# A change to a kernel

A Trainium2 kernel in raw Bass. Each change is traced through the code before it is run; then its result is given, and at the end why.

## The inputs

From the reference program:

~~~python
D_MODEL = 1024
BATCH = 1
SEQ = 512
DEPTH = 2
CHUNK = 64
N_A_LAYERS = DEPTH // 2
N_B_LAYERS = DEPTH - N_A_LAYERS
A_HEADS = 8
A_HEAD_K = 128
A_HEAD_V = 128
A_QK_WIDTH = A_HEADS * A_HEAD_K
A_V_WIDTH = A_HEADS * A_HEAD_V
A_CONV = 4
A_CONV_WIDTH = 2 * A_QK_WIDTH + A_V_WIDTH
A_IN_WIDTH = 2 * A_QK_WIDTH + 2 * A_V_WIDTH + 2 * A_HEADS
B_HEADS = 16
B_HEAD_DIM = 64
B_WIDTH = B_HEADS * B_HEAD_DIM
LEFT_CHUNKS = 8
BAND = (LEFT_CHUNKS + 1) * CHUNK
REL_CLIP = 256
FFN_DIM = 2816
FFN_CONV = 3
EPS = 1e-6
NEG_INF = -1e30
DEPTH_2 = 1
N_HEADS_SB = 8
HEAD_DIM_SB = 64
D_SB = N_HEADS_SB * HEAD_DIM_SB
N_GROUPS_SGU = 8
GROUP_DIM_SGU = 64
D_SGU = N_GROUPS_SGU * GROUP_DIM_SGU
SGU_CHUNK = 128
Q_BLOCK = 128
IN_WIDTHS = (D_SB, D_SB, D_SB, D_SB, D_SGU, D_SGU, D_SGU, D_MODEL, D_MODEL)
D_IN = 4 * D_SB + 3 * D_SGU + 2 * D_MODEL
_drawn_inputs = setup_inputs
def setup_inputs(seed=0):
    out = dict(first_inputs(seed))
    for name, value in second_inputs(seed + 1).items():
        if name != "x":
            out[name + "_2"] = value
    return out
def setup_inputs(seed=0):
    import zlib
    import numpy as np
    out = dict(_drawn_inputs(seed))
    spreads = {}
    factors = {'a_out_norm': 4.032,
     'kv_norm': 8.0,
     'b_norm': 8.0,
     'b_rel_bias': 5.647,
     'f_norm': 2.693,
     'f_conv_b': 5.509,
     'sgu_ln_g_2': 3.434,
     'sgu_ln_b_2': 3.077,
     'b_spatial_2': 2.938}
    for name, (base, spread) in spreads.items():
        noise = np.random.default_rng([zlib.crc32(name.encode()), seed]).standard_normal(out[name].shape)
        drawn = base * np.exp(spread * noise) if base else spread * noise
        out[name] = __import__('jax').numpy.asarray(drawn.astype(out[name].dtype))
    for name, factor in factors.items():
        out[name] = (out[name] * factor).astype(out[name].dtype)
    return out
~~~

## The kernel

This version passes the check below. Parts that the changes do not touch are left out, as marked.

~~~python
from contextlib import ExitStack
import concourse.bass as bass
from concourse import mybir
F32 = mybir.dt.float32
F32R = mybir.dt.float32r
ALU = mybir.AluOpType
ACT = mybir.ActivationFunctionType
AX_X = mybir.AxisListType.X
P = 128
S = 512
D = 1024
KD = D // P
# ... lines 13 to 17 left out
PAIRS = 8
SBP = 4
# ... lines 20 to 40 left out
FROM_ONE_DVE = ("gy_ready", "mg_lo_ready", "mg_ready", "mixed_read", "ob_lo_ready", "sk_o_ready")
# ... lines 42 to 46 left out
def at(steps, name):
    return steps.index(name) + 1
# ... lines 49 to 64 left out
        which = 0 if kc == 8 else 1
# ... lines 66 to 72 left out
def build(nc, xT, w8, w11, w_gates, consts, vecs, a_log, dt_bias, rel_flip, ln_gb, w_spat, b_spat, outT,
          last_stage="out"):
    st = plan()
    stages = ORDER[:ORDER.index(last_stage) + 1]
    ctx = ExitStack()
    with ctx:
# ... lines 79 to 101 left out
        def ev(name):
            if name not in made:
                made[name] = ctx.enter_context(nc.semaphore(name))
            return made[name]
# ... lines 106 to 175 left out
        ext = r.sb("ext", [2 * PAIRS, EXT])
        relf = r.sb("relf", [2 * PAIRS, 513])
# ... lines 178 to 181 left out
        ob_hi = r.sb("ob_hi", [P, PAIRS, S], F32R)
        ob_lo = r.sb("ob_lo", [P, PAIRS, S], F32R)
# ... lines 184 to 193 left out
        at_vs = r.sb("at_vs", [P, NC, 2, 2, 64], F32R)
        at_o = r.sb("at_o", [P, S])
# ... lines 196 to 230 left out
        acc = ctx.enter_context(nc.psum_tensor("acc", [P, 3, S], F32))
# ... lines 232 to 234 left out
        pd = ctx.enter_context(nc.psum_tensor("pd", [P, S], F32))
        ext_dram = nc.dram_tensor("ext_dram", [2 * PAIRS, EXT], F32, kind="Internal").ap()
        bias_dram = nc.dram_tensor("bias_dram", [2 * PAIRS, P, S], F32, kind="Internal").ap()
# ... lines 238 to 243 left out
        acc_done, acc_free = ev("acc_done"), ev("acc_free")
# ... lines 245 to 250 left out
        for name, after in zip(stages, stages[1:]):
# ... lines 252 to 255 left out
        def bank(s, j):
            if s is st["stick_z"] and j >= 2:
                return [acc[:, 2, :], pa[:, 0, :]][j - 2]
            return acc[:, j % s.slots, :]
# ... lines 260 to 263 left out
        def chunks(ap):
            return ap.rearrange("p (t q) -> p t q", t=NC)
# ... lines 266 to 281 left out
        def _(sp):
            def load_x(n):
                part = slice(X_PARTS[n], X_PARTS[n + 1])
# ... lines 285 to 288 left out
            for name in stages:
# ... lines 290 to 314 left out
                if name == "attn":
# ... lines 316 to 318 left out
                    def double_k(i, e):
                        if (i, e) > (0, 0):
                            sp.wait_ge(ev("k_doubled"), 16 * (2 * i + e))
                        sp.wait_ge(ev("kq_lo_ready"), 4 * i + 2 * e + 1)
                        own, other = slice(64 * e, 64 * e + 64), slice(64 - 64 * e, P - 64 * e)
                        sp.dma_start(at_ks[other, e, :, :].bitcast(F32), at_ks[own, e, :, :].bitcast(F32)).then_inc(ev("k_doubled"), 16)
# ... lines 325 to 333 left out
                    for i in range(PAIRS - 1):
                        if i + 3 < PAIRS:
                            load_tile(i + 3, 0)
                        if i == PAIRS - 2 and "b_out" in stages:
# ... lines 338 to 341 left out
                        if i + 3 < PAIRS:
# ... lines 343 to 346 left out
                if name == "b_out":
                    sp.wait_ge(ev("ob_lo_ready"), PAIRS + 1)
# ... lines 349 to 360 left out
        def _(pool):
# ... lines 362 to 378 left out
            pool.dma_start(bias_dram, bass.AP(ext_dram.tensor, P - 1, [[EXT, 2 * PAIRS], [-1, P], [1, S]])
# ... lines 380 to 382 left out
            pool.dma_start(bias_dram[:, 0:64, S - 64:S].rearrange("h p x -> p h x"),
                           negs[:].unsqueeze(1).to_broadcast([64, 2 * PAIRS, 64])).then_inc(ev("bias_table"), 16)
# ... lines 385 to 388 left out
            if "attn" in stages:
                pool.wait_ge(ev("bias_table"), 48)
                pool.wait_ge(acc_free, st["attn"].first)
                for n in range(2 * PAIRS):
# ... lines 393 to 397 left out
            if "stick" in stages:
                pool.wait_ge(acc_free, st["stick_z"].first)
                moved = ((slice(0, LAST), slice(0, LAST)), (slice(LAST, LAST + 1), slice(P - 1, P)), (slice(LAST + 1, P), slice(LAST, P - 1)))
                for to, of in moved:
                    pool.dma_start(order[to, 0:3, :], consts[of, C_SUF:C_NEGD + 1:2, :]).then_inc(ev("tables_landed"), 16)
                for e in range(2):
                    other = slice(64 - 64 * e, P - 64 * e)
# ... lines 405 to 431 left out
        def _(pe):
# ... lines 433 to 469 left out
            def norm(n):
                pe.wait_ge(ev("ssq_added"), KD * (n + 1))
                mm(pd[:], ones, ssq[:], start=True, stop=True).then_inc(ev("norm_sum"), 1)
# ... lines 473 to 477 left out
            for n in range(WAKING):
                mm(pd[:], rr[:, 0, :], rr[:].rearrange("p t q -> p (t q)"), start=True, stop=True)
            s = st["delta"]
            for k in range(KD + 3):
                if k < KD:
# ... lines 483 to 485 left out
                    mm(acc[:, 2, :], wg_hi[:, k, :], xhi[:, k, :], start=(k == 0), stop=False)
                    mm(acc[:, 2, :], wg_hi[:, k, :], xlo[:, k, :], start=False, stop=False)
                    m = mm(acc[:, 2, :], wg_lo[:, k, :], xhi[:, k, :], start=False, stop=(k == KD - 1))
# ... lines 489 to 542 left out
            def levels(i, last):
# ... lines 544 to 546 left out
                for n in range(NL):
# ... lines 548 to 565 left out
                    for t in range(NC):
# ... lines 567 to 570 left out
                        else:
                            m = mm(pd[0:64, t * 64:t * 64 + 64], xm[:, t, 0:64], tt[:, t, 64:P], start=True, stop=True)
# ... lines 573 to 578 left out
            def delta(i, last, last_qkv=False):
# ... lines 580 to 591 left out
                for t in range(NC):
                    q = slice(t * P, t * P + P)
                    if t > 0:
                        pe.wait_ge(ev("state_ready"), i * (NC - 1) + t)
                        mm(pb[:, q], kn[:, q], state[:], start=True, stop=True).then_inc(ev("ks_done"), 1)
                        mm(acc[:, 2, q], state[:], qe[:, q], start=True, stop=False)
# ... lines 598 to 608 left out
                    if t < NC - 1:
                        mm(pd[:, q], kend[:, t, :], vn[:, t, :], start=True, stop=True).then_inc(ev("s_done"), 1)
                    m = mm(acc[:, 2, q], vn[:, t, :], gd[:, t, 1, :], start=(t == 0), stop=True)
# ... lines 612 to 620 left out
                mm(pd[:], ones, sq_o[:], start=True, stop=True).then_inc(ev("o_sums"), 1)
# ... lines 622 to 650 left out
            def ffn(layer, m, n):
# ... lines 652 to 657 left out
                    for j in range(s.n):
                        tile(s, i, j)
                s = st[f"down{layer}"]
                pe.wait_ge(acc_free, s.first - 1)
                with pe.Fori(0, s.bodies) as i:
                    for j in range(s.n):
                        pe.wait_ge(w_lo_ready, s.number(i, j) + 1)
                        if j < 2:
                            pe.wait_ge(ev("hid_lo_ready"), KF * layer + KH * (j + 1))
                        if j % 2 == 0:
                            pe.wait_ge(acc_free, s.number(i, j) - 2)
                        product(s, j, acc[:, j // 2, :], hid_hi, hid_lo, 0, KH, x_at=(j % 2) * KH,
                                first=0 if j % 2 == 0 else -1, last=KH - 1 if j % 2 else -1
                                ).then_inc(acc_done, 1)
            def pieces(s, i, done, upto, last_x=(xhi, xlo)):
                while done < upto:
                    j, k0 = done // KD, done % KD
                    k1 = min(KD, k0 + upto - done)
                    tile(s, i, j, *(last_x if j == 2 else (xhi, xlo)), k0=k0, k1=k1)
                    done += k1 - k0
            def attention(n):
                s = st["attn"]
                units = 8 * PAIRS
                opening(s, 2, 0)
                norm(n)
                pe.wait_ge(acc_free, s.first)
                opening(s, 3, 1, a=xq_hi, b=xq_lo)
                tile(s, 0, 2)
                def dense(done, upto):
                    while done < upto:
# ... lines 688 to 694 stand in the diff
                    o = st["b_out"]
                    for c in range(done, upto):
                        j, k = (c // (KD - 2), c % (KD - 2)) if c < 2 * (KD - 2) else (c - 2 * (KD - 2), KD - 2)
                        pe.wait_ge(ev("ob_lo_ready"), k + 2)
                        tile(o, 0, j, ob_hi, ob_lo, k0=k, k1=k + 1)
                whole, lead = 3 * KD * (PAIRS - 1), 3
                def fill(step, half):
                    done, upto = [min(whole, 3 * n + lead) for n in (step, step + 1)]
                    cut = min(whole, done + 2)
                    if done < whole:
                        dense(*((cut, upto) if half else (done, cut)))
                    elif half:
                        first = -(-(whole - lead) // 3)
                        next_dense(*((n - first) * 14 // (units + 3 - first) for n in (step, step + 1)))
                def turn_v(i):
                    pe.wait_ge(acc_free, s.number(i, 2) + 1)
                    for t in range(NC):
                        m = turn(acc[:, 2, t * P:t * P + P], at_v[:, t * P:t * P + P], ident)
                    m.then_inc(ev("at_v_turned"), 1)
                def scores(u):
                    i, e, b = u // 8, u % 8 // 4, u % 4
                    if b == 0:
                        pe.wait_ge(ev("kq_lo_ready"), 4 * i + 2 * e + 2)
                        pe.wait_ge(ev("k_doubled"), 16 * (2 * i + e + 1))
                    if u >= 2:
                        pe.wait_ge(ev("biased"), u - 1)
                    out, q = pa[:, u % 2, 0:(b + 1) * P], at_qs[:, e, b * P:b * P + P]
                    mm(out, q, at_ks[:, e, 0, 0:(b + 1) * P], start=True, stop=False)
                    mm(out, q, at_ks[:, e, 1, 0:(b + 1) * P], start=False, stop=True).then_inc(ev("scores_done"), 1)
                dense(0, lead)
                turn_v(0)
                scores(0)
                for step in range(units + 3):
                    if step + 1 < units:
                        scores(step + 1)
                    fill(step, 0)
                    if 2 <= step < units + 2:
                        u, b = step - 2, (step - 2) % 4
                        pe.wait_ge(ev("prob_ready"), u + 1)
                        if u >= 2:
                            pe.wait_ge(ev("pt_lo_ready"), u - 1)
                        for k in range(b + 1):
                            m = turn([pb, pc][u % 2][:, k * P:k * P + P], prob[:, u % 3, k * P:k * P + P], ident)
                        m.then_inc(ev("prob_turned"), 1)
                    fill(step, 1)
# ... lines 740 to 746 stand in the diff
                            v = at_vs[:, k, n % 2, :, :].rearrange("p a d -> p (a d)")
                            p = slice(4 * k, 3 * k + 4)
                            mm(pd[:, k * P:S], v, pt_hi[:, p, :].rearrange("p b q -> p (b q)"), start=(k == 0), stop=False)
                            m = mm(pd[:, k * P:S], v, pt_lo[:, p, :].rearrange("p b q -> p (b q)"), start=False, stop=(k == 3))
                        m.then_inc(ev("pv_done"), 1)
                    if step % 8 == 0 and 0 < step < units:
                        turn_v(step // 8)
            def stick():
                s = st["stick"]
                units = 8 * SBP
                pieces(s, 0, 0, 3 * KD)
                pe.wait_ge(ev("heads_zeroed"), 7)
                def dense(done, upto):
                    while done < upto:
                        i, j, k0 = 1 + done // (3 * KD), done % (3 * KD) // KD, done % KD
                        k1 = min(KD, k0 + upto - done)
                        if j == 1 and k0 == 0:
                            pe.wait_ge(ev("sk_vt_ready"), i)
                        if i < SBP:
                            tile(s, i, j, k0=k0, k1=k1)
                        else:
                            tile(st["sgu"], 0, j, k0=k0, k1=k1)
                        done += k1 - k0
                def upto(step):
                    whole = 3 * KD * (SBP - 1)
                    if 3 * (step + 2) <= whole:
                        return 3 * (step + 2)
                    first = whole // 3 - 2
                    return whole + (step - first) * 3 * KD // (units + 3 - first)
                def turn_v(i):
                    pe.wait_ge(acc_free, s.number(i, 1) + 1)
                    for t in range(NC):
                        m = turn(acc[:, 1, t * P:t * P + P], sk_v[:, t * P:t * P + P], ident)
# ... lines 780 to 783 left out
                for step in range(units + 4):
                    if step < units:
# ... lines 786 to 795 left out
                    if step >= 4:
# ... lines 797 to 802 left out
                        for c0, c1 in zip(cuts, cuts[1:]):
                            m = mm(pd[:, c0 * P:c1 * P], sk_vt[:, e, i % 2, k, :],
# ... lines 805 to 810 left out
                    if 2 <= step < units + 2:
# ... lines 812 to 818 left out
                    if step % 8 == 6 and step < units - 8:
# ... lines 820 to 844 left out
            def merge():
                s = st["merge"]
                def both_up(i, start=False):
                    pe.wait_ge(w_lo_ready, s.number(i, 2) + 1)
                    pe.wait_ge(acc_free, s.number(i, 2) - 2)
                    product(s, 2, acc[:, 2, :], ya_hi, ya_lo, 0, 4, last=3)
# ... lines 851 to 871 left out
            if "b_out" in stages:
                pe.wait_ge(ev("ob_lo_ready"), PAIRS + 1)
# ... lines 874 to 905 left out
        def _(act):
            A = nc.scalar.activation
            tables = nc.scalar.preload_act_table_set
            def cast(s, i, j):
                act.wait_ge(raw_landed[j], i * 16 + 16 * (s.landed[j] + 1))
                A(split(s, j, 0), raw(s, j), ACT.Copy).then_inc(w_hi_ready, 1)
# ... lines 912 to 924 left out
            def split_x(m, gain, hi, k):
                A(hi[:, k, :], h[:, k, :], ACT.Copy, scale=gain[:, k, :]).then_inc(ev("x_hi_ready"), 1)
# ... lines 927 to 935 left out
            def root(n):
                act.wait_ge(ev("norm_sum"), n + 1)
                A(rstd[:], pd[:], ACT.Ln, bias=eps_d, scale=1.0 / D).then_inc(ev("norm_ln"), 1)
# ... lines 939 to 945 left out
            for n, name in enumerate(FROM_ONE_ACT):
                A(begun[:, 8 + n:9 + n], eps_d, ACT.Copy).then_inc(ev(name), 1)
            s = st["delta"]
            act.wait_ge(ev("gains_landed"), 16)
            for k in range(KD):
                if k in X_PARTS:
                    act.wait_ge(ev(f"x_landed{X_PARTS.index(k)}"), 16)
# ... lines 953 to 956 left out
                if k == 0:
                    act.wait_ge(ev("wg_landed"), 16)
                    act.wait_ge(ev("zeroed"), 2)
                    A(wg_hi[:, :, 0:16], wg[:], ACT.Copy).then_inc(ev("wg_hi_ready"), 1)
# ... lines 961 to 968 left out
            def conv_newest(j, head, i):
                w = vec[:, V_ACONV + 32 * (j - 1):V_ACONV + 32 * j].rearrange("p (h t) -> p h t", t=4)
                act.wait_ge(acc_free, s.number(i, j) + 1)
                A(ys[:, j - 1, :], tmp[:, j % 2, :], ACT.Copy, scale=w[:, head, 3:4]).then_inc(ev("conv_newest"), 1)
            def silu(i, j):
# ... lines 974 to 978 left out
                A(kq[:, :, 1, :] if j == 1 else ys[:, j - 1, :], chunks(ys[:, 0, :]) if j == 1 else ys[:, j - 1, :], ACT.Silu
# ... lines 980 to 983 left out
            def square_q(i):
# ... lines 985 to 987 left out
                A(chunks(sq[:, 0, :]), kq[:, :, 1, :], ACT.Square, scale=EPS ** 0.5 * P).then_inc(ev("q_squared"), 1)
# ... lines 989 to 1018 left out
            def kend_of(i):
                act.wait_ge(ev("k_turned"), i + 1)
                for t in range(NC):
                    x = A(kend[:, t, :], pb[:, t * P:t * P + P], ACT.Copy, scale=kes[:, i, t:t + 1])
                x.then_inc(ev("kend_ready"), 1)
            def bv_of(i):
                act.wait_ge(ev("v_turned"), i + 1)
                for t in range(NC):
                    x = A(bv[:, t, :], pc[:, t * P:t * P + P], ACT.Copy, scale=beta[:, i, t:t + 1])
# ... lines 1028 to 1031 left out
            def delta(i, last, last_qkv=False):
# ... lines 1033 to 1051 left out
                def vn_of(t):
                    act.wait_ge(ev("v_done"), i * NC + (t + 1))
                    A(vn[:, t, :], pc[:, t * P:t * P + P], ACT.Copy).then_inc(ev("vn_ready"), 1)
# ... lines 1055 to 1068 left out
                A(sq_o[:], acc[:, 2, :], ACT.Square).then_inc(ev("o_squared"), 1)
                A(osb[:], acc[:, 2, :], ACT.Copy)
# ... lines 1071 to 1073 left out
                A(ro[:], pd[:], ACT.Ln, bias=eps_q, scale=1.0 / P).then_inc(ev("o_ln"), 1)
# ... lines 1075 to 1081 left out
                A(o_hi[:, i, :], oy[:], ACT.Copy).then_inc(ev("o_hi_ready"), 1)
# ... lines 1083 to 1120 left out
                                    act.wait_ge(ev("ssq2_added"), i * per + m)
                                A(tmp_more[:, 0, :], h[:, i * per + m, :], ACT.Square, scale=gains(G_FIN)[:, i * per + m, :]
                                  ).then_inc(ev("hg_squared"), 1)
                        if end:
                            cast_ahead(s, i, j, last)
                each(act, s.bodies, body)
            def ffn(layer, n, after, gain):
                s = st[f"up{layer}"]
                w = vec[:, V_FCONV + 132 * layer:V_FCONV + 132 * layer + 132].rearrange("p (g f t) -> p g f t", g=2, t=3)
                wb = vec[:, V_FBIAS + 44 * layer:V_FBIAS + 44 * layer + 44].rearrange("p (g f a) -> p g f a", g=2, a=1)
                tables("silu_and_others")
                def body(i, last):
                    for j in range(4):
                        f, g = i * 2 + j // 2, j % 2
                        cast_ahead(s, i, j, last)
                        act.wait_ge(acc_free, s.number(i, j) + 1)
                        A(fy[:, j, :], tmp[:, j % 2, :], ACT.Identity, scale=w[:, g, f, 2:3], bias=wb[:, g, f, :]
                          ).then_inc(ev("ffn_newest"), 1)
                        if g == 1:
                            act.wait_ge(ev("ffn_conv"), i * 4 + (2 * KF * layer + j))
                            A(fy[:, j - 1, :], fy[:, j - 1, :], ACT.Silu).then_inc(ev("gate_silu"), 1)
                            act.wait_ge(ev("hid_ready"), f + (KF * layer + 1))
                            A(hid_hi[:, f, :], fy[:, j, :], ACT.Copy).then_inc(ev("hid_hi_ready"), 1)
                each(act, s.bodies, body)
                residual(f"down{layer}", n, after, gain)
            def attention():
                s = st["attn"]
                units = 8 * PAIRS
                def head_hi(i, e, j):
                    own = slice(64 * e, 64 * e + 64)
                    act.wait_ge(acc_free, s.number(i, j) + 1)
# ... lines 1152 to 1164 stand in the diff
                head_hi(0, 0, 1)
# ... lines 1166 to 1182 stand in the diff
                        A(prob[:, u % 3, 0:w], prob[:, u % 3, 0:w], ACT.Exp, bias=nmax[:, u % 8:u % 8 + 1], scale=-1.0,
                          accum_out=psum_[:, u % 8:u % 8 + 1]).then_inc(ev("prob_exp"), 1)
                    if 1 <= step < units + 1:
                        u, w = step - 1, ((step - 1) % 4 + 1) * P
                        act.wait_ge(ev("prob_rsum"), u + 1)
                        A(prob[:, u % 3, 0:w], prob[:, u % 3, 0:w], ACT.Copy, scale=psum_[:, u % 8:u % 8 + 1]).then_inc(ev("prob_ready"), 1)
                    if 2 <= step < units + 2:
                        u, b = step - 2, (step - 2) % 4
                        act.wait_ge(ev("prob_turned"), u + 1)
# ... lines 1192 to 1204 stand in the diff
                        if r in (2, 5, 7) and i < PAIRS - 2:
                            cast_ahead(s, i + 1, (2, 5, 7).index(r), False)
                    if step == units - 12:
                        act.wait_ge(acc_done, s.number(PAIRS - 1, 0) + 1)
# ... lines 1209 to 1215 stand in the diff
            def stick():
                s = st["stick"]
                tables("natural_log_exp_and_others")
                for j in range(3):
                    cast_ahead(s, 0, j, False)
                act.wait_ge(ev("heads_zeroed"), 4)
                units = 8 * SBP
                def turned_v(i):
                    act.wait_ge(ev("sk_v_turned"), i + 1)
                    for e in range(2):
                        x = A(sk_vt[:, e, i % 2, :, 64 * e:64 * e + 64], chunks(acc[:, 1, :])[:, :, 64 * e:64 * e + 64], ACT.Copy)
                    x.then_inc(ev("sk_vt_ready"), 1)
                turned_v(0)
                for step in range(units + 5):
                    i, v = step // 8, step % 8
                    if step < units:
                        u, e, k = step, step % 2, 3 - step % 8 // 2
                        g = slice(SEG[k], SEG[k] + (4 - k) * P)
                        act.wait_ge(ev("logits_done"), u + 1)
                        A(zs[:, e, g], pa[:, u % 2, 0:(4 - k) * P], ACT.Copy).then_inc(ev("zs_ready"), 1)
                    if 1 <= step < units + 1:
                        u, e, k = step - 1, (step - 1) % 2, 3 - (step - 1) % 8 // 2
                        g = slice(SEG[k], SEG[k] + (4 - k) * P)
                        act.wait_ge(ev("z_abs"), u + 1)
                        A(sw[:, e, g], sw[:, e, g], ACT.Exp, scale=-1.0).then_inc(ev("z_exp"), 1)
                        act.wait_ge(ev("z_exp"), u + 1)
                        A(sw[:, e, g], sw[:, e, g], ACT.Ln, bias=1.0).then_inc(ev("z_ln"), 1)
                    if 3 <= step < units + 3:
                        u, e, k = step - 3, (step - 3) % 2, 3 - (step - 3) % 8 // 2
                        g = slice(SEG[k], SEG[k] + (4 - k) * P)
                        act.wait_ge(ev("dmasked"), u + 1)
                        A(sw[:, e, g], zs[:, e, g], ACT.Exp).then_inc(ev("sw_ready"), 1)
                    if i < SBP - 1 and v in (2, 5, 7):
                        if v == 7:
                            turned_v(i + 1)
                        cast_ahead(s, i + 1, (2, 5, 7).index(v), i + 1 == SBP - 1)
                    if step >= 12 and v == 4:
                        n = step // 8 - 1
                        act.wait_ge(ev("sk_o_ready"), n + 2)
                        A(ya_hi[:, n, :], sk_o[:], ACT.Copy).then_inc(ev("ya_hi_ready"), 1)
            def gating():
                s = st["sgu"]
                def body(i, last):
# ... lines 1259 to 1275 left out
                    A(yb_hi[:, i, :], gy[:], ACT.Copy).then_inc(ev("yb_hi_ready"), 1)
                each(act, GPP, body)
            def merge():
                s = st["merge"]
                tables("sigmoid_and_others")
                def body(i, last):
# ... lines 1282 to 1293 left out
                    A(mg_hi[:, i, :], mg[:, 0, :], ACT.Copy).then_inc(ev("mg_hi_ready"), 1)
# ... lines 1295 to 1315 left out
            if "stick" in stages:
                act.wait_ge(ev("norm_sum"), n + 1)
                A(rstd1, pd[:], ACT.Ln, bias=eps_d, scale=1.0 / D).then_inc(ev("norm_ln"), 1)
# ... lines 1319 to 1347 left out
        def _(dve):
# ... lines 1349 to 1351 left out
            def low(s, i, j):
                dve.wait_ge(w_hi_ready, s.number(i, j) + 1)
                tt_(split(s, j, 1), raw(s, j), split(s, j, 0).bitcast(F32), ALU.subtract).then_inc(w_lo_ready, 1)
            def low_ahead(s, i, j, last):
                if j + s.slots < s.n:
                    low(s, i, j + s.slots)
                elif not last:
                    low(s, i + 1, j + s.slots - s.n)
                elif s.follow:
                    low(s.follow, 0, j + s.slots - s.n)
# ... lines 1362 to 1365 left out
            def split_x(m, gain, hi, lo, k):
                dve.wait_ge(ev("x_hi_ready"), k + (KD * m + 1))
                stt(lo[:, k, :], h[:, k, :], gain[:, k, :], hi[:, k, :].bitcast(F32), ALU.mult, ALU.subtract
# ... lines 1369 to 1379 left out
            for k in range(KD):
                split_x(0, gains(G_A), xhi, xlo, k)
                if k == 0:
                    dve.wait_ge(ev("wg_hi_ready"), 1)
                    dve.wait_ge(ev("zeroed"), 3)
                    tt_(wg_lo[:, :, 0:16], wg[:], wg_hi[:, :, 0:16].bitcast(F32), ALU.subtract).then_inc(ev("wg_lo_ready"), 1)
# ... lines 1386 to 1394 left out
            def take(i, j):
                dve.wait_ge(acc_done, s.number(i, j) + 1)
                out = ys[:, 3, :] if j == 0 else tmp[:, j % 2, :]
                tt_(out, acc[:, j % 2, :], rstd[:], ALU.mult).then_inc(acc_free, 1)
# ... lines 1399 to 1410 left out
            tt_(sq[0:16, 0, :], acc[0:16, 2, :], rstd[0:16, :], ALU.mult).then_inc(ev("gate_dve"), 1)
            take(-1, 1)
# ... lines 1413 to 1435 left out
            tt_(flat(kes), pb[:, 32:64], flat(cc), ALU.subtract).then_inc(ev("gate_dve"), 1)
            conv_older(-1, 1, 0, (3,))
            take(-1, 2)
# ... lines 1439 to 1445 left out
            nc.vector.tensor_copy(ext[:, 0:255], relf[:, 0:1].to_broadcast([2 * PAIRS, 255])).then_inc(ev("ext_ready"), 1)
            nc.vector.tensor_copy(ext[:, 255:EXT], relf[:, 0:EXT - 255]).then_inc(ev("ext_ready"), 1)
            take(-1, 3)
            conv_older(-1, 3, 0)
            NL = len(LEVELS)
            def unit_qk(i):
# ... lines 1452 to 1455 left out
                tt_(kq[:, :, 0, :], chunks(kn[:]), chunks(brow[:]), ALU.mult).then_inc(ev("kb_ready"), 1)
            def exponent(i):
                dve.wait_ge(ev("rows_landed"), i * 32 + 32)
                for t in range(NC):
                    x = ts_(dec[:, t, :], crow[:, t * P:t * P + P], cc[:, i, t:t + 1], 0.0, ALU.subtract, ALU.min)
# ... lines 1461 to 1486 left out
            def decayed_q(i):
                dve.wait_ge(ev("qkv_silu"), i * 3 + 1)
                dve.wait_ge(ev("ecrow_ready"), i + 1)
                tt_(chunks(qe[:]), kq[:, :, 1, :], chunks(ecrow[:]), ALU.mult).then_inc(ev("qe_ready"), 1)
            def delta(i, last, last_qkv=False):
                def between(gap):
# ... lines 1493 to 1496 left out
                    if gap == 0:
                        take(i, 1)
# ... lines 1499 to 1502 left out
                    if gap == 5:
                        take(i, 2)
# ... lines 1505 to 1508 left out
                    if gap == 10:
                        take(i, 3)
                for n in range(NL):
                    dve.wait_ge(ev("x_done"), i * NL + (n + 1))
                    if n < NL - 2:
                        tt_(xm[:], chunks(pb[:]), over_chunks(cst[:, C_LEV + n, :]), ALU.mult).then_inc(ev("xm_ready"), 1)
# ... lines 1515 to 1523 left out
                    if n < NL - 2:
                        tt_(tn[:], tn[:], chunks(pc[:]), ALU.add).then_inc(ev("tn_ready"), 1)
# ... lines 1526 to 1532 left out
                    else:
                        x = pd[0:64, 0:4 * 64].rearrange("p (t c) -> p t c", t=NC)
# ... lines 1535 to 1538 left out
                for t in range(NC):
                    q = slice(t * P, t * P + P)
# ... lines 1541 to 1549 left out
                    if t < NC - 1:
                        dve.wait_ge(ev("s_done"), i * (NC - 1) + (t + 1))
                        if t == 0:
                            nc.vector.tensor_copy(state[:], pd[:, q]).then_inc(ev("state_ready"), 1)
                        else:
                            dve.wait_ge(ev("state_ready"), i * (NC - 1) + t)
                            stt(state[:], state[:], ecl[:, i, t:t + 1], pd[:, q], ALU.mult, ALU.add
# ... lines 1557 to 1569 left out
                if not last:
                    decayed_q(i + 1)
                    dve.wait_ge(ev("oy_ready"), i + 1)
                    take(i + 1, 0)
                dve.wait_ge(ev("bias_table"), 48)
                dve.wait_ge(ev("o_hi_ready"), i + 1)
                tt_(o_lo[:, i, :], oy[:], o_hi[:, i, :].bitcast(F32), ALU.subtract).then_inc(ev("o_lo_ready"), 1)
# ... lines 1577 to 1581 left out
            take(0, 0)
# ... lines 1583 to 1589 left out
            def residual(name, n, m_x=None, gain=None):
# ... lines 1591 to 1596 left out
                def body(i, last):
                    for j in range(s.n):
                        m = j if s.kc == KD else j // 2
                        if s.kc == KD or j % 2:
                            dve.wait_ge(acc_done, s.number(i, j) + 1)
                            tt_(h[:, i * per + m, :], h[:, i * per + m, :], acc[:, m % 2, :], ALU.add
                                ).then_inc(acc_free, 1 if s.kc == KD else 2)
                        end = last and j == s.n - 1
                        if not end:
                            low_ahead(s, i, j, last)
# ... lines 1607 to 1617 left out
                        if end:
                            low_ahead(s, i, j, last)
                each(dve, s.bodies, body)
            def ffn(layer, n, m_x, gain):
# ... lines 1622 to 1624 left out
                def body(i, last):
                    for j in range(4):
                        f, g = i * 2 + j // 2, j % 2
                        dve.wait_ge(acc_done, s.number(i, j) + 1)
                        tt_(tmp[:, j % 2, :], acc[:, j % 2, :], rstd[:], ALU.mult).then_inc(acc_free, 1)
                        low_ahead(s, i, j, last)
                        dve.wait_ge(ev("ffn_newest"), i * 4 + (2 * KF * layer + j + 1))
                        stt(fy[:, j, 1:S], tmp[:, j % 2, 0:S - 1], w[:, g, f, 1:2], fy[:, j, 1:S], ALU.mult, ALU.add
                            ).then_inc(ev("ffn_tap"), 1)
                        dve.wait_ge(ev("ffn_tap"), i * 4 + (2 * KF * layer + j + 1))
                        stt(fy[:, j, 2:S], tmp[:, j % 2, 0:S - 2], w[:, g, f, 0:1], fy[:, j, 2:S], ALU.mult, ALU.add
                            ).then_inc(ev("ffn_conv"), 1)
                        if g == 1:
                            dve.wait_ge(ev("gate_silu"), f + (KF * layer + 1))
                            dve.wait_ge(ev("ffn_conv"), i * 4 + (2 * KF * layer + j + 1))
                            tt_(fy[:, j, :], fy[:, j, :], fy[:, j - 1, :], ALU.mult).then_inc(ev("hid_ready"), 1)
                            dve.wait_ge(ev("hid_hi_ready"), f + (KF * layer + 1))
                            tt_(hid_lo[:, f, :], fy[:, j, :], hid_hi[:, f, :].bitcast(F32), ALU.subtract
                                ).then_inc(ev("hid_lo_ready"), 1)
                each(dve, s.bodies, body)
                residual(f"down{layer}", n, m_x, gain)
            def attention(n):
                s = st["attn"]
                units = 8 * PAIRS
                def take(i, j):
                    dve.wait_ge(acc_done, s.number(i, j) + 1)
                    if j == 1:
                        stt(at_q, acc[:, 1, :], 0.125, rstd[:], ALU.mult, ALU.mult).then_inc(acc_free, 1)
                    else:
                        tt_([at_k, None, at_v[:]][j], acc[:, j, :], rstd[:], ALU.mult).then_inc(acc_free, 1)
                def head_lo(i, e, j):
                    own, other = slice(64 * e, 64 * e + 64), slice(64 - 64 * e, P - 64 * e)
                    dve.wait_ge(acc_free, s.number(i, j) + 1)
# ... lines 1658 to 1667 stand in the diff
                head_lo(0, 0, 0)
                take(0, 1)
                low_ahead(s, 0, 1, False)
                head_lo(0, 0, 1)
                head_lo(0, 1, 0)
# ... lines 1673 to 1681 stand in the diff
                        if u % 4 == 0:
                            dve.wait_ge(ev("bias_landed"), 16 * (u // 4 + 1))
                        dve.wait_ge(ev("scores_done"), u + 1)
                        if u >= 3:
                            dve.wait_ge(ev("prob_turned"), u - 2)
                        nc.vector.tensor_tensor_reduce(prob[:, u % 3, 0:w], pa[:, u % 2, 0:w], bias[:, e, S - w:S], -1.0, TOP,
                                                       ALU.add, ALU.min, nmax[:, u % 8:u % 8 + 1]).then_inc(ev("biased"), 1)
                    if 1 <= step < units + 1:
                        u = step - 1
                        dve.wait_ge(ev("prob_exp"), u + 1)
                        nc.vector.reciprocal(psum_[:, u % 8:u % 8 + 1], psum_[:, u % 8:u % 8 + 1]).then_inc(ev("prob_rsum"), 1)
                    if 3 <= step < units + 3:
                        u, b = step - 3, (step - 3) % 4
# ... lines 1695 to 1726 stand in the diff
            def stick():
                s = st["stick"]
                def take(i, j):
                    dve.wait_ge(acc_done, s.number(i, j) + 1)
                    if j < 2:
                        out = chunks([sk_k[:, i % 2, :], sk_v[:]][j])
                        y, f = chunks(acc[:, j, :]), chunks(rstd[:])
                        tt_(out[:, :, 0:LAST], y[:, :, 0:LAST], f[:, :, 0:LAST], ALU.mult)
                        tt_(out[:, :, LAST:LAST + 1], y[:, :, P - 1:P], f[:, :, P - 1:P], ALU.mult)
                        tt_(out[:, :, LAST + 1:P], y[:, :, LAST:P - 1], f[:, :, LAST:P - 1], ALU.mult).then_inc(acc_free, 1)
                    else:
                        for e in range(2):
                            own = slice(64 * e, 64 * e + 64)
                            x = stt(sk_q[own, i % 2, e, :], acc[own, 2, :], 0.125, rstd[own, :], ALU.mult, ALU.mult)
                        x.then_inc(acc_free, 1)
                for j in range(3):
                    if j == 2:
                        dve.wait_ge(ev("heads_zeroed"), 7)
                    take(0, j)
                    low_ahead(s, 0, j, False)
                units = 8 * SBP
                for step in range(units + 5):
                    i, v = step // 8, step % 8
                    ahead = i < SBP - 1
                    if ahead and v == 7:
                        take(i + 1, 2)
                    if step < units:
                        u, e, k = step, step % 2, 3 - step % 8 // 2
                        g = slice(SEG[k], SEG[k] + (4 - k) * P)
                        dve.wait_ge(ev("zs_ready"), u + 1)
                        stt(sw[:, e, g], zs[:, e, g], -1.0, zs[:, e, g], ALU.mult, ALU.max).then_inc(ev("z_abs"), 1)
                    if 3 <= step < units + 3:
                        u, e, k = step - 3, (step - 3) % 2, 3 - (step - 3) % 8 // 2
                        g = slice(SEG[k], SEG[k] + (4 - k) * P)
                        dve.wait_ge(ev("suffix_done"), u + 1)
                        tt_(zs[:, e, g], zs[:, e, g], [pb, pc][u % 2][:, 0:(4 - k) * P], ALU.subtract
# ... lines 1763 to 1766 left out
                    if 1 <= step < units + 1:
                        u, e, k = step - 1, (step - 1) % 2, 3 - (step - 1) % 8 // 2
                        g = slice(SEG[k], SEG[k] + (4 - k) * P)
# ... lines 1770 to 1773 left out
                        if k < 3:
                            later = slice(SEG[k] + P, SEG[k] + (4 - k) * P)
# ... lines 1776 to 1778 left out
                    if ahead and v in (2, 5):
                        take(i + 1, v // 3)
                    if ahead and v in (3, 6):
                        low_ahead(s, i + 1, v // 3 - 1, i + 1 == SBP - 1)
                    if 0 < i < SBP and v == 0:
                        low_ahead(s, i, 2, i == SBP - 1)
                    if step >= 11 and v == 3:
                        n = step // 8 - 1
                        dve.wait_ge(ev("sk_o_done"), n + 1)
                        tt_(sk_o[:], pd[:], sk_z[:, n, :], ALU.mult).then_inc(ev("sk_o_ready"), 1)
                    if step >= 12 and v == 4:
                        n = step // 8 - 1
                        dve.wait_ge(ev("ya_hi_ready"), n + 1)
                        tt_(ya_lo[:, n, :], sk_o[:], ya_hi[:, n, :].bitcast(F32), ALU.subtract).then_inc(ev("ya_lo_ready"), 1)
            def gating():
                s = st["sgu"]
                def body(i, last):
                    for j in range(3):
                        dve.wait_ge(acc_done, s.number(i, j) + 1)
                        tt_([gv, gu, gz][j][:], acc[:, j, :], rstd[:], ALU.mult).then_inc(acc_free, 1)
                    for j in range(3):
                        low_ahead(s, i, j, last)
# ... lines 1801 to 1807 left out
                    tt_(xc[:], turned, mu[:].unsqueeze(2).to_broadcast(g8), ALU.subtract).then_inc(ev("vnorm_step"), 1)
# ... lines 1809 to 1825 left out
                    tt_(chunks(gy[:]), chunks(pc[:]), over_chunks(bsp[:, i, :]), ALU.add).then_inc(ev("mixed_read"), 1)
# ... lines 1827 to 1830 left out
                    tt_(yb_lo[:, i, :], gy[:], yb_hi[:, i, :].bitcast(F32), ALU.subtract).then_inc(ev("yb_lo_ready"), 1)
                each(dve, GPP, body)
            def merge():
                s = st["merge"]
                def body(i, last):
                    for j in range(2):
                        dve.wait_ge(acc_done, s.number(i, j) + 1)
                        tt_(ga[:, j, :], acc[:, j, :], rstd[:], ALU.mult).then_inc(acc_free, 1)
                        low_ahead(s, i, j, last)
# ... lines 1840 to 1843 left out
                    tt_(mg[:, 0, :], acc[:, 2, :], ga[:, 0, :], ALU.mult).then_inc(acc_free, 1)
# ... lines 1845 to 1849 left out
                    else:
                        low_ahead(s, i, 2, last)
                    dve.wait_ge(ev("mg_hi_ready"), i + 2)
                    dve.wait_ge(ev("mg_ready"), i + 2)
                    tt_(mg_lo[:, i, :], mg[:, 0, :], mg_hi[:, i, :].bitcast(F32), ALU.subtract).then_inc(ev("mg_lo_ready"), 1)
# ... lines 1855 to 1872 left out
            if "stick" in stages:
# ... lines 1874 to 1882 left out
                for j in range(4):
# ... lines 1884 to 1887 left out
                    if j < 2:
                        low_ahead(s, 0, j, True)
# ... lines 1890 to 1923 left out
def kernel(**inputs):
# ... lines 1925 to 1940 left out
    order.append(stack([kv[:PAIRS], kv[PAIRS:], q], 1).reshape(3 * PAIRS, P, KD, P))
# ... lines 1942 to 1985 left out
~~~

## The check

Each version is built for the chip and then run in the instruction-level simulator with its race detector on. The run must end, and the outputs must be finite and agree with the reference within bounds. A version can fail by a data race, a semaphore race, a deadlock, NaN or inf, wrong values, a read of memory that it has not written, or a refusal by the build. The simulator fills memory that was never written with NaN and refuses most reads of bytes that still belong to an earlier tile.

## Change 1, to the kernel above

~~~diff
--- before.py
+++ after.py
@@ -688,7 +688,7 @@
                         i, j, k0 = 1 + done // (3 * KD), done % (3 * KD) // KD, done % KD
                         k1 = min(KD, k0 + upto - done)
                         if j == 2 and k0 == 0:
-                            pe.wait_ge(ev("vt_lo_ready"), 2 * i)
+                            pe.wait_ge(ev("vt_lo_ready"), i)
                         tile(s, i, j, *((xq_hi, xq_lo) if j == 1 else (xhi, xlo)), k0=k0, k1=k1)
                         done += k1 - k0
                 def next_dense(done, upto):
@@ -740,7 +740,7 @@
                     if step >= 6 and step % 4 == 2:
                         n = (step - 6) // 4
                         pe.wait_ge(ev("pt_lo_ready"), 4 * n + 4)
-                        pe.wait_ge(ev("vt_lo_ready"), n + 1)
+                        pe.wait_ge(ev("vt_lo_ready"), n // 2 + 1)
                         if n > 0:
                             pe.wait_ge(ev("at_o_steps"), 2 * n)
                         for k in range(NC):
@@ -1152,13 +1152,11 @@
                     if i > 0:
                         act.wait_ge(ev("scores_done"), 8 * i + 4 * e - 4)
                     A([at_ks[own, e, 0, :], at_qs[own, e, :]][j], [at_k, at_q][j][own, :], ACT.Copy).then_inc(ev("kq_hi_ready"), 1)
-                def turned_v(i, e):
+                def turned_v(i):
                     act.wait_ge(ev("at_v_turned"), i + 1)
-                    if e > 0:
-                        act.wait_ge(ev("vt_lo_ready"), 2 * i + 1)
                     if i > 0:
-                        act.wait_ge(ev("pv_done"), 2 * i + e - 1)
-                    A(at_vs[:, :, e, 0, :], chunks(acc[:, 2, :])[:, :, 64 * e:64 * e + 64], ACT.Copy).then_inc(ev("vt_hi_ready"), 1)
+                        act.wait_ge(ev("pv_done"), 2 * i)
+                    A(at_vs[:, :, :, 0, :], chunks(acc[:, 2, :]).rearrange("p t (e d) -> p t e d", e=2), ACT.Copy).then_inc(ev("vt_hi_ready"), 1)
                 cast_ahead(s, 0, 0, False)
                 head_hi(0, 0, 0)
                 cast_ahead(s, 0, 1, False)
@@ -1166,17 +1164,9 @@
                 head_hi(0, 1, 0)
                 head_hi(0, 1, 1)
                 cast_ahead(s, 0, 2, False)
-                turned_v(0, 0)
-                turned_v(0, 1)
-                for step in range(units + 5):
+                turned_v(0)
+                for step in range(units + 6):
                     i, r = step // 8, step % 8
-                    if 7 <= step < units + 4 and step % 4 == 3:
-                        n = (step - 7) // 4
-                        own = slice(64 * (n % 2), 64 * (n % 2) + 64)
-                        act.wait_ge(ev("pv_done"), n + 1)
-                        if n >= 2:
-                            act.wait_ge(ev("ob_lo_ready"), n // 2 + 1)
-                        A(at_o[own, :], pd[64:P, :], ACT.Copy).then_inc(ev("at_o_steps"), 1)
                     if step < units:
                         u, w = step, (step % 4 + 1) * P
                         act.wait_ge(ev("biased"), u + 1)
@@ -1192,13 +1182,18 @@
                         if b == 0 and u > 0:
                             act.wait_ge(ev("pv_done"), u // 4)
                         A(turned(pt_hi, b), chunks([pb, pc][u % 2][:])[:, 0:b + 1, :], ACT.Copy).then_inc(ev("pt_hi_ready"), 1)
+                    if 7 <= step < units + 4 and step % 4 == 3:
+                        n = (step - 7) // 4
+                        own = slice(64 * (n % 2), 64 * (n % 2) + 64)
+                        act.wait_ge(ev("pv_done"), n + 1)
+                        if n >= 2:
+                            act.wait_ge(ev("ob_lo_ready"), n // 2 + 1)
+                        A(at_o[own, :], pd[64:P, :], ACT.Copy).then_inc(ev("at_o_steps"), 1)
                     if 0 < i < PAIRS:
                         if r in (0, 1):
                             head_hi(i, 1, r)
-                        if r == 1:
-                            turned_v(i, 0)
-                        if r == 3:
-                            turned_v(i, 1)
+                        if r == 2:
+                            turned_v(i)
                     if i < PAIRS - 1:
                         if r in (4, 5):
                             head_hi(i + 1, 0, r - 4)
@@ -1209,7 +1204,7 @@
                         cast(st["b_out"], 0, 0)
                     if step == units - 9:
                         open_stage("b_out", (1,))
-                    if step >= 11 and r == 3:
+                    if step >= 12 and r == 4:
                         n = step // 8 - 1
                         act.wait_ge(ev("at_o_steps"), 4 * n + 4)
                         A(ob_hi[:, n, :], at_o[:], ACT.Copy).then_inc(ev("ob_hi_ready"), 1)
@@ -1658,10 +1653,10 @@
                     dve.wait_ge(ev("kq_hi_ready"), 4 * i + 2 * e + j + 1)
                     hi, lo = [(at_ks[own, e, 0, :], at_ks[own, e, 1, :]), (at_qs[own, e, :], at_qs[other, e, :])][j]
                     tt_(lo, [at_k, at_q][j][own, :], hi.bitcast(F32), ALU.subtract).then_inc(ev("kq_lo_ready"), 1)
-                def turned_v(i, e):
-                    dve.wait_ge(ev("vt_hi_ready"), 2 * i + e + 1)
-                    tt_(at_vs[:, :, e, 1, :], chunks(acc[:, 2, :])[:, :, 64 * e:64 * e + 64], at_vs[:, :, e, 0, :].bitcast(F32),
-                        ALU.subtract).then_inc(ev("vt_lo_ready"), 1)
+                def turned_v(i):
+                    dve.wait_ge(ev("vt_hi_ready"), i + 1)
+                    tt_(at_vs[:, :, :, 1, :], chunks(acc[:, 2, :]).rearrange("p t (e d) -> p t e d", e=2),
+                        at_vs[:, :, :, 0, :].bitcast(F32), ALU.subtract).then_inc(ev("vt_lo_ready"), 1)
                 dve.wait_ge(ev("rstd_ready"), n)
                 take(0, 0)
                 low_ahead(s, 0, 0, False)
@@ -1673,9 +1668,8 @@
                 head_lo(0, 1, 1)
                 take(0, 2)
                 low_ahead(s, 0, 2, False)
-                turned_v(0, 0)
-                turned_v(0, 1)
-                for step in range(units + 5):
+                turned_v(0)
+                for step in range(units + 6):
                     i, r = step // 8, step % 8
                     if step < units:
                         u, e, w = step, step % 8 // 4, (step % 4 + 1) * P
@@ -1695,32 +1689,30 @@
                         dve.wait_ge(ev("pt_hi_ready"), u + 1)
                         tt_(turned(pt_lo, b), chunks([pb, pc][u % 2][:])[:, 0:b + 1, :], turned(pt_hi, b).bitcast(F32), ALU.subtract
                             ).then_inc(ev("pt_lo_ready"), 1)
-                    if 7 <= step < units + 4 and step % 4 == 3:
-                        n = (step - 7) // 4
+                    if i < PAIRS - 1:
+                        if r in (2, 5, 7):
+                            take(i + 1, (2, 5, 7).index(r))
+                        if r in (5, 6):
+                            head_lo(i + 1, 0, r - 5)
+                        if r in (3, 6) and i < PAIRS - 2:
+                            low_ahead(s, i + 1, r // 3 - 1, False)
+                    if 0 < i < PAIRS:
+                        if r in (1, 2):
+                            head_lo(i, 1, r - 1)
+                        if r == 3:
+                            turned_v(i)
+                        if r == 0 and i < PAIRS - 1:
+                            low_ahead(s, i, 2, False)
+                    if 8 <= step < units + 5 and step % 4 == 0:
+                        n = (step - 8) // 4
                         own = slice(64 * (n % 2), 64 * (n % 2) + 64)
                         dve.wait_ge(ev("at_o_steps"), 2 * n + 1)
                         tt_(at_o[own, :], pd[0:64, :], at_o[own, :], ALU.add).then_inc(ev("at_o_steps"), 1)
-                    if 0 < i < PAIRS:
-                        if r in (0, 1):
-                            head_lo(i, 1, r)
-                        if r == 1:
-                            turned_v(i, 0)
-                        if r == 3:
-                            turned_v(i, 1)
-                        if r == 0 and i < PAIRS - 1:
-                            low_ahead(s, i, 2, False)
-                    if i < PAIRS - 1:
-                        if r in (2, 5, 7):
-                            take(i + 1, (2, 5, 7).index(r))
-                        if r in (4, 5):
-                            head_lo(i + 1, 0, r - 4)
-                        if r in (3, 6) and i < PAIRS - 2:
-                            low_ahead(s, i + 1, r // 3 - 1, False)
                     if step == units - 11:
                         low(st["b_out"], 0, 0)
                     if step == units - 8:
                         open_stage("b_out", (1,))
-                    if step >= 12 and r == 4:
+                    if step >= 13 and r == 5:
                         n = step // 8 - 1
                         dve.wait_ge(ev("ob_hi_ready"), n + 1)
                         tt_(ob_lo[:, n, :], at_o[:], ob_hi[:, n, :].bitcast(F32), ALU.subtract).then_inc(ev("ob_lo_ready"), 1)
~~~

### Trace

1. The hunks, in order.
- PE `dense`: the guard before tile j=2 (bank `acc[:,2]`) goes from `vt_lo_ready` 2i to i.
- PE PV product: `vt_lo_ready` goes from n+1 to n//2+1.
- ACT `turned_v`: one copy for both heads, `acc[:,2]` into `at_vs[:,:,:,0,:]`, after `pv_done` 2i.
- ACT loop: a single prologue call and range `units+6`; the `at_o` copy moves behind the `pt_hi` copy; `turned_v(i)` sits at r=2; `ob_hi` moves to r=4.
- DVE `turned_v`: one subtract per pair, on `vt_hi_ready` i+1.
- DVE loop: range `units+6`; takes now precede the `head_lo` calls; `head_lo(i+1,0,·)` moves to r=5,6 and `head_lo(i,1,·)` to r=1,2; `turned_v(i)` at r=3; the `at_o` add moves to step 4n+8; `ob_lo` moves to r=5.

2. Are the merged operands legal and matched? `at_vs` is `[P, NC, 2, 2, 64]`, and PE reads `at_vs[:, k, n % 2, :, :]` as (hi/lo, d), so the dims are t, e, hi/lo, d. `at_vs[:, :, :, 0, :]` is [P,4,2,64] with element steps 256, 128, 1. The source `"p t (e d) -> p t e d"` is [P,4,2,64] over 512 contiguous PSUM words. Columns 64e..64e+63 go to head e, as before. Three free dims match the "three 3-D patterns" that the Trainium skill's DVE scalar-operand page gives `s3s3d3_tt`, with partitions separate; here t and e also fold into 8 steps of 128. The DVE subtract has one PSUM input and the other in SBUF, and both writers of `at_vs` write SBUF. Legal.

3. Do the new counts cover every read of `at_vs`? Each pair now adds 1 to `vt_lo_ready`. PV n belongs to pair n//2 and waits n//2+1: n=0 and 1 wait 1, n=7 waits 4, n=15 waits 8. Eight increments are produced (prologue plus i=1..7). Closed.

4. Can `turned_v(i)` overwrite values PE still needs? It waits `pv_done` 2i, meaning PVs 0..2i-1 are complete, both heads of pair i-1. For i=1 that is 2; for i=7, 14. DVE writes the low half only after `vt_hi_ready` i+1. Closed by `act.wait_ge(ev("pv_done"), 2 * i)`.

5. Is `acc[:,2]` protected? PE `turn_v(i)` waits `acc_free` for (i,2), then ACT waits `at_v_turned` i+1, and DVE waits ACT. ACT and DVE do not touch the bank together. The next projection tile (i,2) waits `vt_lo_ready` i, which covers pairs 0..i-1: i=1 waits 1, i=7 waits 7. After pair 7, PV 14 waits for 8 before PE leaves the loop, so later work in that bank is covered too.

6. Does that wait form a cycle? Dense index 24(i-1)+16 falls in PE step 8(i-1)+4, half 0 (start 15, cut 17). For i=4 this is step 28, needing pair 3. DVE does pair 3 at step 27, needing ACT step 26, which needs `pv_done` 6, PE PV n=5 at step 26. PV 5 needs `pt_lo_ready` 24 (DVE step 26, before the later blocks), `vt_lo_ready` 3 and `at_o_steps` 10. The last is the DVE add for n=4 at step 24. DVE's step 26 product needs `pt_hi` from ACT step 25. Every edge leads backward. For i=1 the wait is on the prologue.

7. Does ACT's moved `at_o` copy block? At step 4n+7 it follows `pt_hi` for u=4n+5, which needs `prob_turned` 4n+6, PE step 4n+7. PE got there after PV n in step 4n+6. The PE prob turn needs `pt_lo_ready` 4n+4 (DVE step 4n+6) and `prob_ready` 4n+6 (ACT step 4n+6). PE `scores(4n+8)` needs `biased` 4n+7, DVE step 4n+6. No dependence on the moved copy. PV n+1, the next PE product needing it, is at step 4n+10.

8. Are the `at_o_steps` values unique? ACT makes 2n+1 and DVE makes 2n+2. ACT's next copy needs `pv_done` n+2, and PE issues PV n+1 only after `at_o_steps` 2n+2. So the increments alternate. That same wait protects `pd` from being overwritten before the add at 4n+8. The final add is n=15 at step 68, inside `step < units + 5`.

9. Are `ob_hi` and `ob_lo` late enough and complete? Pair n's second head m=2n+1 is added at DVE step 8n+12. ACT `ob_hi` at 8n+12 waits 4n+4, exactly that add; DVE in that step depends on ACT steps up to 8n+11 only, so there is no cycle. `ob_lo` follows at 8n+13: step 13 for pair 0, 37 for pair 3, 69 for pair 7, inside range 70. Reuse of `at_o` for head 2n+2 occurs at ACT step 8n+15, waiting `ob_lo_ready` n+2; the initial 1 comes from `FROM_ONE_DVE`. Closed.

10. Does `take` overwrite `at_k` or `at_q` early, being placed first? At r=2, `take(i+1,0)` writes `at_k`, and in the same step `head_lo(i,1,1)` reads `at_q`, not `at_k`. The `at_k` reader `head_lo(i,1,0)` is at r=1. It waited for ACT's read by `kq_hi_ready`, so ACT is ordered as well. The DVE queue is strict FIFO, and the earlier reader precedes the writer. `take(i+1,1)` at r=5 comes after the `at_q` read at r=2. `take(i+1,2)` at r=7 comes after PE's `at_v` read, proved by `vt_hi_ready` at r=3.

11. Do heads arrive for scores in order? The low sequence stays (i,0,0), (i,0,1), (i,1,0), (i,1,1). `scores(8i+4)` is in PE step 8i+3 and needs 4i+4, made at DVE r=2. `scores(8i+8)` in step 8i+7 needs 4i+6, made at r=6. ACT supplies the matching highs at r=1 and r=5. At r=5 `take(i+1,1)` frees ACT's `head_hi(i+1,0,1)` before DVE blocks anywhere on it. The SP doubling waits `4*i+2*e+1`, made at r=1 or r=5, so its DMA has one or more steps.

12. Do weight splits or the next stage stall? `low_ahead` keeps the order r=3, 6, 0, behind casts at r=2, 5, 7. Tile (i+1,0) ends in PE step 8i+1 and is taken at r=2; (i+1,1) ends in 8i+4, taken at r=5; (i+1,2) ends in 8i+6, taken at r=7. `next_dense` starts at step 55: c=5 at step 60 needs pair 5 (DVE 53), and c=12 at step 66 needs pair 6 (DVE 61). Both are earlier. The `cast_ahead` and SP `load_tile` bodies are left out; their printed calls keep their order.

13. Weighing: no failing access or cycle was found. The riskiest new access is the merged ACT overwrite of both heads in `at_vs`; `act.wait_ge(ev("pv_done"), 2 * i)` closes it, with `vt_lo_ready` counts of i and n//2+1 consistent. The remaining risk is in the omitted lines. The forecast is a pass.

Verdict before the run: it passes the check (chance of passing: 91 in 100).

### Result

The version failed with a data race.

~~~text
RaceCondition: Single-core race (core 0)
WRITE(tmp_59) without proper synchronization with prior op READ(tmp_59) which is DVE instruction #866, but this WRITE is only synchronized with DVE instructions through #864.
Prior Instruction I-8983 : DVE TensorTensor wait:S[kq_hi_ready]>=7 out=[dt.float32r@at_ks_116_set+132608:[[2048, 64], [1, 512]]] in=[dt.float32@tmp_59_set+65536:[[1024, 64], [1, 512]], dt.float32@at_ks_116_set+132096:[[2048, 64], [1, 512]]] op=AluOpType.subtract  update:S[kq_lo_ready]++1
Current Instruction I-8992 : DVE TensorTensor wait:S[acc_done]>=107 out=[dt.float32@tmp_59_set:[[1024, 128], [1, 512]]] in=[dt.float32@acc_set:[[1536, 128], [1, 512]], dt.float32@rstd_55_set:[[512, 128], [1, 512]]] op=AluOpType.mult  update:S[acc_free]++1
~~~

## Trying a fix

The message names a DVE write, `take(2, 0)` into `at_k` on `acc_done` 107, against a DVE read, #866, on `kq_hi_ready` 7. From 4i+2e+j+1 = 7 the read is `head_lo(1, 1, 0)`. The change moved that call from r=0 to r=1, behind step 9's `biased`, reciprocal (#864) and `pt_lo` subtract. In step 10 the waits on `prob_exp` and `pt_hi_ready` precede `take`; the latest DVE completion they carry back is step 9's reciprocal, through `prob_rsum` 9, hence "through #864". At r=0 the read stood before step 9's `biased`, which `prob_exp` covers. Queue order alone does not close it. A repair must wait for `kq_lo_ready` 4i+3 before the overwrite, keeping the new schedule. `take(i + 1, 1)` at r=5 needs none: step r=3's `biased` follows the `at_q` read and returns at r=4.

~~~diff
--- before.py
+++ after.py
@@ -1692,4 +1692,6 @@
                     if i < PAIRS - 1:
                         if r in (2, 5, 7):
+                            if r == 2:
+                                dve.wait_ge(ev("kq_lo_ready"), 4 * i + 3)
                             take(i + 1, (2, 5, 7).index(r))
                         if r in (5, 6):
~~~

The wait names the completion of `head_lo(i, 1, 0)`, whose increment makes 4i+3, so the overwrite of `at_k` follows the read for every pair. For i=0 the prologue already made 4. The awaited instruction stands earlier in the DVE queue, so no cycle arises, and the next increment in steady state comes after the wait. The remaining risk is another ordering lost by the moved blocks, perhaps in left-out lines; the printed ones appear covered. Chance of passing: 88 in 100.

The patched version passed the check.

The run confirms that the wait on `kq_lo_ready` closes the reported race and that no second fault showed in the simulator; the patched version was not run on a chip. It cures the fault and keeps the whole change, giving up only the freedom to issue `take(i + 1, 0)` before that read completes. "A repair must wait for `kq_lo_ready` 4i+3" is too strong: `head_lo(i, 1, 0)` placed ahead of `biased` at r=1 would also be covered.

## Why change 1 failed

The rule comes from the message: a later DVE write needs a semaphore path or an explicit drain proving that the earlier DVE read completed; queue order does not count. Before the change, the read was followed by `biased` and the reciprocal of the next step, and both come back through ACT before the overwrite.

On a chip, harm is unlikely (not run). The Trainium skill gives VectorE a strict FIFO, and three DVE compute instructions stand between read and write. Its measured same-engine hazards there are read-after-write, removed by one intervening op; it does not rule on this write-after-read.

The trace in hindsight. Step 10 went wrong. It visited the exact pair, then closed it with "The DVE queue is strict FIFO, and the earlier reader precedes the writer." It assumed that issue order satisfies the race detector. The code's own same-engine waits, such as `dve.wait_ge(ev("ffn_tap"), ...)` ahead of the next DVE tap, hinted that it does not. Tracing back which DVE instruction each wait before the `take` proves complete would have shown the gap.

The same FIFO reason was used for `take(i + 1, 1)` at r=5. That conclusion holds, but because later DVE instructions come back through ACT, so the patched version leaves it alone. Step 13's choice of the `at_vs` overwrite as the riskiest access was misplaced, and its finding of no failing access was false.

To carry over. When a reader on one engine is moved closer to a same-engine overwrite of its buffer, find the semaphore wait before the overwrite that proves this reader complete. Between two DVE compute instructions, queue order alone does not satisfy this race detector.
